# A change to a kernel

A Trainium2 kernel in raw Bass. Each change is traced through the code before it is run; then its result is given, and at the end why.

## The inputs

From the reference program:

~~~python
D_MODEL = 1024
BATCH = 1
SEQ = 512
DEPTH = 1
DEC_BATCH = 8
DEC_SEQ = 4
PAST_LEN = 4096
PAGE_SIZE = 128
S5_WIDTH = D_MODEL // 2
S5_GROUP = 16
S5_GROUPS = S5_WIDTH // S5_GROUP
S5_STATE = 64
CONV_WIDTH = D_MODEL // 2
CONV_K = 31
N_MEM = 256
XA_HEADS = 4
XA_HEAD_DIM = D_MODEL // 8
XA_WIDTH = XA_HEADS * XA_HEAD_DIM
N_BRANCH = 3
IN_WIDTH = S5_WIDTH + 2 * CONV_WIDTH + XA_WIDTH + N_BRANCH * D_MODEL
PEER_HEADS = 8
PEER_NKEYS = 128
PEER_N_EXPERTS = PEER_NKEYS * PEER_NKEYS
PEER_KEY_DIM = D_MODEL // 4
PEER_HALF = PEER_KEY_DIM // 2
PEER_TOPK = 16
PEER_BLOCK = 256
RMS_EPS = 1e-6
LN_EPS = 1e-5
kernel_name = 'hybrid_s5_conformer_memxattn_peer_step'
~~~

The reference program's inputs, by name, type and shape:

~~~text
x_prompt: float32 [1, 512, 1024]
x_sample: float32 [8, 4, 1024]
mem_prompt: float32 [1, 256, 1024]
state_ssm_re: float32 [1, 8, 32, 64]
state_ssm_im: float32 [1, 8, 32, 64]
state_conv: float32 [1, 8, 30, 512]
cache_mem_k: float32 [1, 8, 256, 4, 128]
cache_mem_v: float32 [1, 8, 256, 4, 128]
norm1_g: float32 [1, 1024]
w_in: float32 [1, 1024, 5120]
b_in: float32 [1, 5120]
s5_log_dt: float32 [1, 32]
s5_a_re: float32 [1, 32, 64]
s5_a_im: float32 [1, 32, 64]
s5_b_re: float32 [1, 32, 64, 16]
s5_b_im: float32 [1, 32, 64, 16]
s5_c_re: float32 [1, 32, 16, 64]
s5_c_im: float32 [1, 32, 16, 64]
s5_d: float32 [1, 32, 16]
s5_glu_w: float32 [1, 512, 512]
s5_glu_b: float32 [1, 512]
w_s5_proj: float32 [1, 512, 1024]
conv_dw_w: float32 [1, 31, 512]
conv_dw_b: float32 [1, 512]
conv_ln_g: float32 [1, 512]
conv_ln_b: float32 [1, 512]
w_conv_proj: float32 [1, 512, 1024]
mem_norm_g: float32 [1, 1024]
w_mem_k: float32 [1, 1024, 512]
w_mem_v: float32 [1, 1024, 512]
w_xa_proj: float32 [1, 512, 1024]
w_out: float32 [1, 1024, 1024]
norm2_g: float32 [1, 1024]
peer_w_q: float32 [1, 1024, 2048]
peer_sub_keys: float32 [1, 2, 128, 128]
peer_u: float32 [1, 16384, 1024]
peer_v: float32 [1, 16384, 1024]
final_norm_g: float32 [1024]
~~~

## The kernel

This version passes the check below. Parts that the changes do not touch are left out, as marked.

~~~python
from contextlib import ExitStack
import concourse.bass as bass
from concourse import mybir
F32 = mybir.dt.float32
I32 = mybir.dt.int32
U32 = mybir.dt.uint32
ALU = mybir.AluOpType
ACT = mybir.ActivationFunctionType
AX = mybir.AxisListType
P = 128
D = 1024
KD = D // P
HALF = 512 // P
SEQ, NB, NT = 512, 8, 4
# ... lines 15 to 25 left out
MEM = 256
PH = 8
TOPK = 16
TILES = SEQ // P
RMS_EPS, LN_EPS = 1e-6, 1e-5
PI = 3.141592653589793
TWO_PI_HI = 6.28125
# ... lines 33 to 38 stand in the diff
    COLS[_name] = (_at, _n)
    _at += _n
N_CONST = _at
N_S5 = 3 * G + 4 * G * CG
JOBS = (["ssm", "ssx"] + [f"k{c}" for c in range(4)] + ["v"]
        + [f"{a}{c}" for c in range(4) for a in ("ag", "ai")]
        + [f"u{c}" for c in range(4)]
# ... lines 46 to 53 left out
JOB_NUMBER = {n: i for i, n in enumerate(JOBS)}
GATE0 = len(JOBS)
_after = _after_jobs = GATE0 + 4 * LOOP_JOBS
TAIL = [f"o{c}" for c in range(8)] + ["ss2"] + [f"{a}{t}" for t in range(5) for a in ("xt", "ht")]
# ... lines 58 to 60 left out
ROUTE0 = _after + len(TAIL)
# ... lines 62 to 64 left out
WS = 6
# ... lines 66 to 71 left out
LOADED_BEFORE = {n: JOB_NUMBER["v" if LOADS[i - WS][0] == "v" else LOADS[i - WS]]
# ... lines 73 to 75 left out
def hybrid_step(nc, a, o):
    ctx = ExitStack()
    with ctx:
        def sem(name):
            return ctx.enter_context(nc.semaphore(name))
        arena = ctx.enter_context(nc.sbuf_tensor("arena", [P, 52992], F32))
        pairs = [ctx.enter_context(nc.psum_tensor(f"pair{i}", [P, 2, 512], F32)) for i in range(4)]
        ubuf = nc.dram_tensor("ubuf", [G * CG, TOK], F32, kind="Internal").ap()
        ybuf = nc.dram_tensor("ybuf", [G * CG, TOK], F32, kind="Internal").ap()
        def at(start, *shape):
            n = 1
            for x in shape:
                n *= x
            v = arena[:, start:start + n]
            names = "abcd"[:len(shape)]
            if len(shape) > 1:
                v = v.rearrange(f"p ({' '.join(names)}) -> p {' '.join(names)}",
                                **{x: s for x, s in zip(names[1:], shape[1:])})
            return v
        wring = at(0, WS, 1024)
# ... lines 96 to 106 left out
        Y = at(R + 14336 + 4160, G, NC)
        Ys = at(R + 14336 + 4160 + 2048, G, NB)
        h2T = at(R + 14336, KD, TOK)
        U = at(R + 22016, G, NC)
# ... lines 111 to 148 left out
        xbT = at(6144, KD, 5 * P)
        h2 = at(11264, 5, D)
# ... lines 151 to 157 left out
        xb = at(44320, 5, D)
        expert = at(49440, 5 * PH, TOPK).bitcast(U32)
        gate = at(50080, 5 * PH, TOPK)
# ... lines 161 to 165 left out
        idx_s = at(Q0 + 128, 32).bitcast(U32)
        gate_s = at(Q0 + 160, 32)
        fold = at(Q0 + 192, 32)
        esum, ers = at(Q0 + 224, 1), at(Q0 + 225, 1)
        fss, frs = at(Q0 + 226, 1), at(Q0 + 227, 1)
        iota16 = at(Q0 + 228, TOPK)
        qbuf = at(4096, 2, 5 * P)
        cand = at(5376, 16, 16)
        eq = at(5632, 16, 16)
        tv = at(5888, 2, TOPK)
        tif = at(5920, 2, TOPK)
        tiu = at(5952, 2, TOPK).bitcast(U32)
        cv = at(5984, TOPK)
        ciu = at(6000, TOPK).bitcast(U32)
        hlu = at(6016, 2, TOPK).bitcast(U32)
# ... lines 181 to 188 stand in the diff
            s = COLS[name][0] + i
            return const[:, s:s + n]
        consts_in, s5_in, x_in, mem_in, h0_in = (sem(n) for n in ("consts_in", "s5_in", "x_in", "mem_in", "h0_in"))
        w_in = [sem(f"w_in{i}") for i in range(WS)]
        full = [sem(f"full{i}") for i in range(4)]
        free = [sem(f"free{i}") for i in range(4)]
        made = sem("made")
        pool_step, dve_step, conv_step, scan_step, route_step = (sem(n) for n in (
            "pool_step", "dve_step", "conv_step", "scan_step", "route_step"))
        msq_ok, xsq_ok, rms_ok, m_ok, n_ok = (sem(n) for n in ("msq_ok", "xsq_ok", "rms_ok", "m_ok", "n_ok"))
        epad_ok, s5_scan_in = sem("epad_ok"), sem("s5_functions_ok")
        ain_zero, ain_ok, conv_out, mem_out, state_out = (sem(n) for n in (
            "ain_history_in", "ain_ok", "conv_out", "mem_out", "state_out"))
        t_zero, t_in = sem("t_zero"), sem("t_in")
        us_zero, ubuf_ok, u_ok, scan_ok, ybuf_ok, y_in = (sem(n) for n in (
            "us_zero", "ubuf_ok", "u_in_chunks", "scan_ok", "ybuf_ok", "y_in"))
        max_ok, p_ok = sem("max_ok"), sem("p_ok")
        cin = [sem(f"cache_in{i}") for i in range(3)]
        c_used = [sem(f"cache_used{i}") for i in range(3)]
        zz_ok, zg_ok, lnx_ok, lsq_ok, lr_ok, cact_ok = (sem(n) for n in (
# ... lines 209 to 215 stand in the diff
            "u_used", "v_used", "gel_ok", "w_ok", "idxv_ok", "diag_ok"))
        slot_free = sem("slot_free")
        acc_step, acc_ok, fsq_ok, fms_ok, frt_ok, yt_ok, yt_out = (sem(n) for n in (
            "acc_step", "acc_ok", "fsq_ok", "fms_ok", "frt_ok", "yt_ok", "yt_out"))
        block = ctx.enter_context(nc.Block())
        def pair(name):
            return pairs[JOB[name][0]]
        def filled(eng, name):
            p, n = JOB[name]
            eng.wait_ge(full[p], n + 1)
            return pairs[p]
        def emptied(eng, name):
            p, n = JOB[name]
# ... lines 229 to 234 stand in the diff
            return p[:, :, 0:HT]
        def halves(v):
            return v.rearrange("p (a b) -> p a b", a=2)
        def utq(j):
            v = ut[:, j, :]
            return (v[:, 0:SEQ].rearrange("p (j c) -> p j c", j=L),
                    v[:, SEQ:].rearrange("p (t b) -> p t b", t=NT))
        def finish_act(act, t, rows):
# ... lines 243 to 249 stand in the diff
        def _(sp):
            sp.dma_start(s5p, a["s5_pack"]).then_inc(s5_in, 16)
            sp.dma_start(memT, a["mem_t"]).then_inc(mem_in, 16)
            sp.dma_start(const, a["consts"]).then_inc(consts_in, 16)
            sp.dma_start(nT, a["x_t"]).then_inc(x_in, 16)
            def load(name, src, k=KD):
                s, n = LOAD[name]
                if n:
                    before = LOADED_BEFORE[name]
                    sp.wait_ge(full[before % 4], before // 4 + 1)
                sp.dma_start(wring[:, s, 0:k * P], src).then_inc(w_in[s], 16)
# ... lines 261 to 264 left out
            sp.dma_start(h0.rearrange("p a b c -> p (a b c)"), a["h0"]).then_inc(h0_in, 16)
            for j in range(4):
                load(f"ag{j}", a["w_in"][8 + j])
                load(f"ai{j}", a["w_in"][4 + j])
            for j in range(4):
                load(f"u{j}", a["w_in"][j])
# ... lines 271 to 273 left out
            for n in range(2 * NB):
                if n >= 3:
                    sp.wait_ge(c_used[n % 3], n // 3)
                src = a["cache_k"][n] if n < NB else a["cache_v"][n - NB]
                sp.dma_start(cring[:, n % 3, :], src).then_inc(cin[n % 3], 16)
            for j in range(4):
                load(f"glu{j}", a["glu_w"][j], HALF)
            with sp.Fori(0, 4) as i:
                for r in range(2):
                    for b in range(6):
                        n = WGATE0 + 6 * r + b
                        s = n % WS
                        job = GATE0 + 6 * r + b - 6
                        sp.wait_ge(full[job % 4], job // 4 + 1 + 3 * i)
                        if b < 3:
                            sp.dma_start(wring[:, s, :], a["w_in"][bass.ds(16 + 8 * b + r + 2 * i, 1)]
                                         .rearrange("a p n -> (a p) n")).then_inc(w_in[s], 16)
                        else:
                            sp.dma_start(wring[:, s, 0:512], a["proj"][b - 3][bass.ds(r + 2 * i, 1)]
                                         .rearrange("a p n -> (a p) n")).then_inc(w_in[s], 16)
            for j in range(8):
                load(f"o{j}", a["w_out"][j])
                if j == 3:
                    sp.wait_ge(zz_ok, 4)
                    sp.wait_ge(state_out, 32)
                    sp.dma_start(h2T, a["x_t"]).then_inc(x2_in, 16)
            for b in range(4):
                before = JOB_NUMBER[f"o{b + 2}"]
                sp.wait_ge(full[before % 4], before // 4 + 1)
# ... lines 303 to 314 stand in the diff
                rows = P if t < TILES else NB * NT
                sp.dma_start(o["y"][t * P:t * P + rows, :], ytile[0:rows, :]).then_inc(yt_out, 16)
            sp.wait_ge(yt_out, 16 * (TILES + 1))
            sp.wait_ge(conv_out, 16 * (1 + HALF))
            sp.wait_ge(mem_out, 32)
            sp.wait_ge(state_out, 32)
        def loads_before_route(s):
            return (WROUTE0 - s + WS - 1) // WS
        @block.gpsimd
        def _(pool):
# ... lines 325 to 383 left out
            def gather_u(n, par):
                pool.wait_ge(routed, n + 1)
                for j in range(TOPK):
                    first = isinstance(n, int) and n == 0 and j < RING
                    if not first:
                        pool.wait_ge(u_used, TOPK * n + (j - RING + 1))
                        pool.sem_inc(slot_free, 1)
                    pool.indirect_dma_start(uring[:, j % RING, :], None, a["peer_u"],
                                            bass.IndirectOffsetOnAxis(ap=idx_u[:, par, j:j + 1], axis=0)
                                            ).then_inc(u_in[j % RING], 16)
            def gather_v(n, par):
                pool.wait_ge(idxv_ok, n + 1)
                for j in range(TOPK):
                    first = isinstance(n, int) and n == 0 and j < RING
                    if not first:
                        pool.wait_ge(v_used, TOPK * n + (j - RING + 1))
                        pool.sem_inc(slot_free, 1)
                    pool.indirect_dma_start(vring[:, j % RING, :], None, a["peer_v"],
                                            bass.IndirectOffsetOnAxis(ap=idx_v[:, par, j:j + 1], axis=0)
# ... lines 403 to 430 stand in the diff
                                        bass.IndirectOffsetOnAxis(ap=idx_s[:, j:j + 1], axis=0)
                                        ).then_inc(v_in[j % RING], 16)
        @block.tensor
        def _(pe):
            def begin(name):
                p, n = JOB[name]
                if n:
                    pe.wait_ge(free[p], n)
                return pairs[p]
            def loaded(name):
                s, n = LOAD[name]
                pe.wait_ge(w_in[s], 16 * (n + 1))
                return wring[:, s, :].rearrange("p (k m) -> p k m", m=P)
            def product(ps, w, rhs, k, step=True):
                for j in range(k):
                    for h in range(2):
                        mm = pe.matmul(ps[:, h, 0:HT], w[:, j, :], rhs[:, j, h * HT:(h + 1) * HT],
                                       start=(j == 0), stop=(j == k - 1))
                return mm
            def weighted(name, rhs, k=KD):
                w = loaded(name)
                ps = begin(name)
                product(ps, w, rhs, k).then_inc(full[JOB[name][0]], 1)
# ... lines 454 to 458 left out
            mm.then_inc(full[0], 1)
# ... lines 460 to 465 left out
            mm.then_inc(full[1], 1)
            pe.wait_ge(m_ok, KD)
            for j in range(4):
# ... lines 469 to 472 left out
                mm.then_inc(full[JOB[f"k{j}"][0]], 1)
# ... lines 474 to 480 left out
            mm.then_inc(full[JOB["v"][0]], 1)
            pe.wait_ge(n_ok, KD)
# ... lines 483 to 493 left out
            mm.then_inc(full[JOB["T"][0]], 1)
            for b in range(4):
# ... lines 496 to 498 left out
                mm.then_inc(full[JOB[f"ET{b}"][0]], 1)
# ... lines 500 to 502 left out
            for e in range(2):
                for h in range(2):
# ... lines 505 to 508 left out
                    mm.then_inc(full[JOB[f"z{e}{h}"][0]], 1)
            for j in range(4):
                weighted(f"q{j}", nT)
            def channel_sums(name, src):
# ... lines 513 to 519 left out
                mm.then_inc(full[JOB[name][0]], 1)
# ... lines 521 to 564 left out
            mm.then_inc(full[JOB["ys"][0]], 1)
# ... lines 566 to 568 left out
            mm.then_inc(full[JOB["zs"][0]], 1)
            pe.wait_ge(scan_ok, 1)
            for h in range(2):
# ... lines 572 to 576 left out
                mm.then_inc(full[JOB[f"y{h}"][0]], 1)
# ... lines 578 to 588 left out
            mm.then_inc(full[JOB["ss_s"][0]], 1)
            pe.wait_ge(full[JOB["ss_s"][0]], JOB["ss_s"][1] + 1)
# ... lines 591 to 595 left out
            mm.then_inc(full[JOB["ss_t"][0]], 1)
# ... lines 597 to 600 left out
            mm.then_inc(full[JOB["ss_p"][0]], 1)
# ... lines 602 to 614 left out
            mm.then_inc(full[JOB["ss_o"][0]], 1)
# ... lines 616 to 622 left out
            with pe.Fori(0, 4) as i:
                for r in range(2):
                    for b in range(6):
                        job, ld = GATE0 + 6 * r + b, WGATE0 + 6 * r + b
                        p, s = job % 4, ld % WS
                        pe.wait_ge(w_in[s], 16 * (ld // WS + 1) + 32 * i)
                        pe.wait_ge(free[p], job // 4 + 3 * i)
                        w = wring[:, s, :].rearrange("p (k m) -> p k m", m=P)
                        mm = product(pairs[p], w, nT if b < 3 else (zg, cact, qT)[b - 3], KD if b < 3 else HALF)
                        mm.then_inc(full[p], 1)
            pe.wait_ge(merged_ok, 2 * KD)
# ... lines 634 to 636 left out
            for k in range(KD):
                pe.wait_ge(h2sq_ok, k + 1)
                for h in range(2):
                    mm = pe.matmul(ps[:, h, 0:HT], ones, h2sq[:, k, h * HT:(h + 1) * HT],
                                   start=(k == 0), stop=(k == KD - 1))
            mm.then_inc(full[JOB["ss2"][0]], 1)
            pe.wait_ge(xbT_ok, KD)
            for t in range(TILES + 1):
                ps = flat(begin(f"xt{t}"), 1024)
                for k in range(KD):
                    mm = pe.transpose(ps[:, k * P:(k + 1) * P], xbT[:, k, t * P:(t + 1) * P], ident)
                mm.then_inc(full[JOB[f"xt{t}"][0]], 1)
                ps = flat(begin(f"ht{t}"), 1024)
                rows = P if t < TILES else NB * NT
                for k in range(KD):
# ... lines 652 to 680 stand in the diff
                    for h in range(2):
                        mm = pe.matmul(pairs[par][:, h, :], diag[:, j % RING, :],
# ... lines 683 to 697 stand in the diff
                for h in range(2):
                    mm = pe.matmul(pairs[0][0:32, h, :], diag[:, j % RING, 0:32],
                                   vring[:, j % RING, h * 512:(h + 1) * 512], start=(j == 0), stop=(j == 31))
                mm.then_inc(v_used, 1)
        @block.scalar
        def _(act):
            act.wait_ge(mem_in, 16)
            for k in range(KD):
                act.activation(msq[:, k, :], memT[:, k, :], ACT.Square).then_inc(msq_ok, 1)
            act.wait_ge(x_in, 16)
            for k in range(KD):
                act.activation(xsq[:, k, :], nT[:, k, :], ACT.Square).then_inc(xsq_ok, 1)
# ... lines 710 to 725 left out
            act.activation(vm.rearrange("p a b -> p (a b)"), flat(ps, 1024), ACT.Copy).then_inc(drained("v"), 1)
# ... lines 727 to 769 left out
            for j in range(HALF):
# ... lines 771 to 774 left out
                act.activation(lsq[:, j, :], cact[:, j, :], ACT.Square).then_inc(lsq_ok, 1)
            scale = float(P) ** -0.5
            for t in range(TILES):
                ps = flat(filled(act, f"as{t}"), 1024).rearrange("p (h m) -> p h m", h=HEADS)
                act.wait_ge(max_ok, t + 1)
                for h in range(HEADS):
                    ins = act.activation(Pm[:, h, :], ps[:, h, :], ACT.Exp, bias=nmx[:, h:h + 1], scale=scale,
                                         accum_out=asum[:, h:h + 1])
                ins.then_inc(drained(f"as{t}"), 1)
# ... lines 784 to 818 left out
            with act.Fori(0, 4) as i:
                for r in range(2):
                    for b in range(3):
                        job = GATE0 + 6 * r + b
                        act.wait_ge(full[job % 4], job // 4 + 1 + 3 * i)
                        act.wait_ge(merged_ok, 2 * r + 4 * i)
                        act.activation(halves(gsg[:, r, b, :]), two(pairs[job % 4]), ACT.Sigmoid,
                                       bias=const[:, bass.ds(16 + 8 * b + r + 2 * i, 1)]
                                       ).then_inc(free[job % 4], 1)
            for k in range(KD):
                emptied(act, f"o{k}")
                act.activation(h2sq[:, k, :], h2T[:, k, :], ACT.Square).then_inc(h2sq_ok, 1)
            emptied(act, "ss2")
            act.activation(h2r, h2r, ACT.Sqrt).then_inc(h2r_ok, 1)
            for t in range(TILES + 1):
                ps = filled(act, f"xt{t}")
                act.activation(xb[:, t, :], flat(ps, 1024), ACT.Copy).then_inc(drained(f"xt{t}"), 1)
# ... lines 836 to 847 stand in the diff
                                       ps[:, 1, SEQ - HT:HT].unsqueeze(1).to_broadcast([P, 3, 32]),
# ... lines 849 to 855 stand in the diff
                act.wait_ge(cdiff, n + 1)
                act.activation(ce, cv, ACT.Exp, accum_out=esum).then_inc(cexp, 1)
            def gelu_of(n, par):
                act.wait_ge(u_used, TOPK * n + TOPK)
                act.activation(gel[:, par, :], dots[:, par, :], ACT.Gelu).then_inc(gel_ok, 1)
            def diags(n, lo, hi):
                for j in range(lo, hi):
                    if not (isinstance(n, int) and n == 0 and j < RING):
                        act.wait_ge(v_used, TOPK * n + (j - RING + 1))
# ... lines 865 to 911 stand in the diff
        @block.vector
        def _(dve):
            steps = [0]
            def link(ins):
                steps[0] += 1
                ins.then_inc(dve_step, 1)
                dve.wait_ge(dve_step, steps[0])
            tt, ts, stt = dve.tensor_tensor, dve.tensor_scalar, dve.scalar_tensor_tensor
# ... lines 920 to 997 left out
            ts(mr, ps[:, 0, 0:MEM], 1.0 / D, RMS_EPS, ALU.mult, ALU.add).then_inc(free[0], 1)
# ... lines 999 to 1001 left out
            for k in range(KD):
                stt(memT[:, k, :], memT[:, k, :], c("gm", k), mr, ALU.mult, ALU.mult).then_inc(m_ok, 1)
            ps = filled(dve, "ssx")
            ts(halves(xr), two(ps), 1.0 / D, RMS_EPS, ALU.mult, ALU.add).then_inc(free[1], 1)
# ... lines 1006 to 1060 left out
            for j in range(HALF):
                ins = stt(halves(cact[:, j, :]), two(ps), -1.0 / 512, halves(cact[:, j, :]), ALU.mult, ALU.add)
# ... lines 1063 to 1066 left out
            for t in range(TILES):
# ... lines 1068 to 1073 left out
                if t == 0:
                    ps = filled(dve, "lnv")
                    ts(halves(lrs), two(ps), 1.0 / 512, LN_EPS, ALU.mult, ALU.add).then_inc(drained("lnv"), 1)
                    dve.wait_ge(lr_ok, 1)
                    link(dve.reciprocal(lrs, lrs))
                    for j in range(HALF):
                        stt(cact[:, j, :], cact[:, j, :], c("lg", j), lrs, ALU.mult, ALU.mult).then_inc(lnx_ok, 1)
# ... lines 1081 to 1086 left out
            with dve.Fori(0, NC // 4) as i:
                for r in range(4):
# ... lines 1089 to 1092 left out
                    for e in range(2):
                        ins = tt(dve_t[:, 1, e * G:(e + 1) * G],
                                 flatZ[:, (1 - e) * G:(2 - e) * G, bass.ds(4 * i + r, 1)]
                                 .rearrange("p a b -> p (a b)"), B8[:, e, :], ALU.mult)
                    ins.then_inc(scan_step, 1)
                    dve.wait_ge(scan_step, n + 1 + per * i)
                    tt(dve_t[:, 0, :], dve_t[:, 0, :], dve_t[:, 1, :], ALU.add).then_inc(scan_step, 1)
                    dve.wait_ge(scan_step, n + 2 + per * i)
                    tt(dst, dst, dve_t[:, 0, :], ALU.add).then_inc(scan_step, 1)
# ... lines 1102 to 1104 left out
            for g in range(G):
                ins = stt(Ys[:, g, :], Us[:, g, :], c("d", g), ps[:, 0, NB * g:NB * (g + 1)], ALU.mult, ALU.add)
            ins.then_inc(drained("ys"), 1)
# ... lines 1108 to 1115 left out
            for h in range(2):
                ps = flat(filled(dve, f"y{h}"), 1024).rearrange("p (g n) -> p g n", g=16)
                for g in range(16):
                    ins = stt(Y[:, 16 * h + g, :], U[:, 16 * h + g, :], c("d", 16 * h + g), ps[:, g, :],
                              ALU.mult, ALU.add)
                ins.then_inc(drained(f"y{h}"), 1)
# ... lines 1122 to 1127 left out
            for j in range(HALF):
                p, n = JOB[f"glu{j}"]
                dve.wait_ge(free[p], n + 1)
                tt(zg[:, j, :], zg[:, j, :], zz[:, j, :], ALU.mult).then_inc(zg_ok, 1)
            mflat = merged.rearrange("p k t -> p (k t)")
            with dve.Fori(0, 4) as i:
                for r in range(2):
                    dst = mflat[:, bass.ds((2 * i + r) * TOK, TOK)]
                    for b in range(3):
                        gj, job = GATE0 + 6 * r + b, GATE0 + 6 * r + 3 + b
                        dve.wait_ge(free[gj % 4], gj // 4 + 1 + 3 * i)
                        dve.wait_ge(full[job % 4], job // 4 + 1 + 3 * i)
                        tt(halves(gtmp if b else dst), halves(gsg[:, r, b, :]), two(pairs[job % 4]), ALU.mult
                           ).then_inc(free[job % 4], 1)
                        dve.wait_ge(free[job % 4], job // 4 + 1 + 3 * i)
                        if b:
                            tt(dst, dst, gtmp, ALU.add).then_inc(merged_ok, 1)
                            dve.wait_ge(merged_ok, 2 * r + b + 4 * i)
            dve.wait_ge(x2_in, 16)
            for j in range(8):
                ps = filled(dve, f"o{j}")
                tt(halves(h2T[:, j, :]), two(ps), halves(h2T[:, j, :]), ALU.add).then_inc(drained(f"o{j}"), 1)
            ps = filled(dve, "ss2")
            ts(halves(h2r), two(ps), 1.0 / D, RMS_EPS, ALU.mult, ALU.add).then_inc(drained("ss2"), 1)
            dve.wait_ge(h2r_ok, 1)
            link(dve.reciprocal(h2r, h2r))
            for k in range(KD):
                link(stt(xbT[:, k, 0:TOK], h2T[:, k, :], c("g2", k), h2r, ALU.mult, ALU.mult))
                dve.tensor_copy(xbT[:, k, TOK:].rearrange("p (r t) -> p r t", r=3),
                                xbT[:, k, SEQ:TOK].unsqueeze(1).to_broadcast([P, 3, 32])).then_inc(xbT_ok, 1)
            dve.wait_ge(iota_ok, 1)
            dve.wait_ge(state_out, 32)
            link(dve.tensor_copy(iota16, iota16.bitcast(I32)))
            link(tt(fold, ident[:, 0:32], ident[:, 32:64], ALU.add))
            link(tt(fold, fold, ident[:, 64:96], ALU.add))
# ... lines 1163 to 1169 stand in the diff
                    ins.then_inc(route_step, 1)
# ... lines 1171 to 1178 stand in the diff
                    v = sw[:, s, :]
                    step(dve.max(tv[:, s, 0:8], v))
                    step(dve.max_index(tiu[:, s, 0:8], tv[:, s, 0:8], v))
                    step(dve.match_replace(v, tv[:, s, 0:8], v, NEG))
                    step(dve.max(tv[:, s, 8:16], v))
                    step(dve.max_index(tiu[:, s, 8:16], tv[:, s, 8:16], v))
                step(tt(cand, tv[:, 0, :].unsqueeze(2).to_broadcast([P, 16, 16]),
                        tv[:, 1, :].unsqueeze(1).to_broadcast([P, 16, 16]), ALU.add))
                cf = cand.rearrange("p a b -> p (a b)")
                step(dve.max(cv[:, 0:8], cf))
                step(dve.max_index(ciu[:, 0:8], cv[:, 0:8], cf))
                step(dve.match_replace(cf, cv[:, 0:8], cf, NEG))
                step(dve.max(cv[:, 8:16], cf))
                step(dve.max_index(ciu[:, 8:16], cv[:, 8:16], cf))
                step(ts(hlu[:, 0, :], ciu, 4, None, ALU.logical_shift_right))
                step(ts(hlu[:, 1, :], ciu, 15, None, ALU.bitwise_and))
                step(dve.tensor_copy(hlf, hlu))
# ... lines 1196 to 1202 stand in the diff
                    step(tt(eq, eq, tif[:, s, :].unsqueeze(1).to_broadcast([P, 16, 16]), ALU.mult))
# ... lines 1204 to 1210 stand in the diff
                    dve.tensor_copy(idx_u[:, par, :], i12[:, 0, :]).then_inc(routed, 1)
                    dve.wait_ge(routed, n + 1)
            def dot(n, par, x):
                for j in range(TOPK):
                    dve.wait_ge(u_in[j % RING], 32 * n + 16 * (j // RING + 1))
                    u = uring[:, j % RING, :]
                    dve.tensor_tensor_reduce(u, u, x, 1.0, 0.0, ALU.mult, ALU.add, dots[:, par, j:j + 1]
                                             ).then_inc(u_used, 1)
            def weigh(n, par):
                dve.wait_ge(gel_ok, n + 1)
                w = gatf[:, bass.ds(n * TOPK, TOPK)]
# ... lines 1222 to 1304 stand in the diff
def kernel(x_prompt, x_sample, mem_prompt, state_ssm_re, state_ssm_im, state_conv,
           cache_mem_k, cache_mem_v, norm1_g, w_in, b_in, s5_log_dt, s5_a_re, s5_a_im,
           s5_b_re, s5_b_im, s5_c_re, s5_c_im, s5_d, s5_glu_w, s5_glu_b, w_s5_proj,
           conv_dw_w, conv_dw_b, conv_ln_g, conv_ln_b, w_conv_proj, mem_norm_g,
           w_mem_k, w_mem_v, w_xa_proj, w_out, norm2_g, peer_w_q, peer_sub_keys,
           peer_u, peer_v, final_norm_g):
# ... lines 1311 to 1322 left out
    x = np.concatenate([np.asarray(x_prompt)[0], np.asarray(x_sample).reshape(NB * NT, D)], 0)
    conv_w = np.asarray(conv_dw_w)[0].T.reshape(HALF, P, TAPS).transpose(1, 0, 2).reshape(P, HALF * TAPS)
    keys = np.asarray(peer_sub_keys)[0].transpose(2, 0, 1).reshape(P, 2 * P)
# ... lines 1326 to 1357 left out
    y, sp, ss, cp, cs, mk, mv = (np.asarray(got[f"out_{k}"]) for k, _ in OUTS)
    def rows(v):
# ... lines 1360 to 1367 left out
~~~

## The check

Each version is built for the chip and then run in the instruction-level simulator with its race detector on. The run must end, and the outputs must be finite and agree with the reference within bounds. A version can fail by a data race, a semaphore race, a deadlock, NaN or inf, wrong values, a read of memory that it has not written, or a refusal by the build. The simulator fills memory that was never written with NaN and refuses most reads of bytes that still belong to an earlier tile.

## Change 1, to the kernel above

~~~diff
--- before.py
+++ after.py
@@ -33,6 +33,7 @@
 TWO_PI_LO = 2 * PI - TWO_PI_HI
 NEG = -3.0e38
 RING = 8
+LAG = 2
 COLS, _at = {}, 0
 for _name, _n in (("b_in", 40), ("g1", 8), ("gm", 8), ("g2", 8), ("glu_b", 4), ("cw", 4 * TAPS),
                   ("cb", 4), ("lg", 4), ("lb", 4), ("d", G), ("keys", 256)):
@@ -181,8 +182,6 @@
         hlf = at(6048, 2, TOPK)
         i12 = at(6080, 2, TOPK)
         ce = at(6112, TOPK)
-        xbcur = at(6144, D)
-        acc = at(7168, D)
         ytile = at(8192, D)
         gf = at(9216, D)
         def c(name, i=0, n=1):
@@ -209,7 +208,7 @@
             "zz_ok", "zg_ok", "lnx_ok", "lsq_ok", "lr_ok", "cact_ok"))
         merged_ok, x2_in, h2sq_ok, h2r_ok, xbT_ok, gf_in, iota_ok = (sem(n) for n in (
             "merged_ok", "x2_in", "h2sq_ok", "h2r_ok", "xbT_ok", "gf_in", "iota_ok"))
-        routed, cdiff, cexp, xload = (sem(n) for n in ("routed", "cdiff", "cexp", "xload"))
+        routed, samples_routed, cdiff, cexp = (sem(n) for n in ("routed", "samples_routed", "cdiff", "cexp"))
         u_in = [sem(f"u_in{i}") for i in range(RING)]
         v_in = [sem(f"v_in{i}") for i in range(RING)]
         u_used, v_used, gel_ok, w_ok, idxv_ok, diag_ok = (sem(n) for n in (
@@ -229,6 +228,9 @@
             eng.wait_ge(free[p], n + 1)
         def drained(name):
             return free[JOB[name][0]]
+        def head_job(head, b):
+            p = 2 + b % 2
+            return p, (ROUTE0 - p + 3) // 4 + b // 2 + 2 * head
         def flat(p, n=TOK):
             return p.rearrange("p a b -> p (a b)")[:, 0:n]
         def two(p):
@@ -243,7 +245,7 @@
             act.wait_ge(acc_ok, t + 1)
             if t:
                 act.wait_ge(yt_out, 16 * t)
-            act.activation(ytile[0:rows, :], acc[0:rows, :], ACT.Square, accum_out=fss[0:rows, :]).then_inc(fsq_ok, 1)
+            act.activation(ytile[0:rows, :], h2[0:rows, t, :], ACT.Square, accum_out=fss[0:rows, :]).then_inc(fsq_ok, 1)
             act.wait_ge(fms_ok, t + 1)
             act.activation(frs[0:rows, :], frs[0:rows, :], ACT.Sqrt).then_inc(frt_ok, 1)
         @block.sync
@@ -303,12 +305,12 @@
                 sp.dma_start(wring[:, b, :], a["peer_q"][b]).then_inc(w_in[b], 16)
             with sp.Fori(1, 4) as i:
                 for b in range(4):
-                    job = ROUTE0 + 4 * (b // 2) + b % 2 - 8
-                    sp.wait_ge(full[job % 4], job // 4 + 1 + 2 * i)
+                    p, n = head_job(2 * i + b // 2 - 2, b % 2)
+                    sp.wait_ge(full[p], n + 1)
                     sp.dma_start(wring[:, b, :], a["peer_q"][bass.ds(4 * i + b, 1)]
                                  .rearrange("a p n -> (a p) n")).then_inc(w_in[b], 16)
-            job = ROUTE0 + 31
-            sp.wait_ge(full[job % 4], job // 4 + 1)
+            p, n = head_job(PH - 1, 1)
+            sp.wait_ge(full[p], n + 1)
             sp.dma_start(gf, a["final_g"].partition_broadcast(P)).then_inc(gf_in, 16)
             for t in range(TILES + 1):
                 sp.wait_ge(yt_ok, t + 1)
@@ -403,28 +405,22 @@
                                             ).then_inc(v_in[j % RING], 16)
             gather_u(0, 0)
             gather_u(1, 1)
-            with pool.Fori(1, 4) as i:
-                gather_u(2 * i, 0)
-                gather_u(2 * i + 1, 1)
-            gather_u(8, 0)
-            gather_v(0, 0)
-            gather_u(9, 1)
-            gather_v(1, 1)
-            with pool.Fori(5, 16) as i:
-                gather_u(2 * i, 0)
-                gather_v(2 * i - PH, 0)
-                gather_u(2 * i + 1, 1)
-                gather_v(2 * i + 1 - PH, 1)
-            with pool.Fori(12, 16) as i:
-                gather_v(2 * i, 0)
-                gather_v(2 * i + 1, 1)
+            for n in range(2):
+                gather_u(n + LAG, n)
+                gather_v(n, n)
+            with pool.Fori(2, TILES * PH // 2) as i:
+                for r in range(2):
+                    gather_u(2 * i + r, r)
+                    gather_v(2 * i + r - LAG, r)
             n = TOPK * TILES * PH
-            pool.wait_ge(routed, TILES * PH + 3)
+            pool.wait_ge(samples_routed, 1)
             for j in range(32):
                 pool.wait_ge(u_used, n + j - RING + 1)
                 pool.indirect_dma_start(uring[:, j % RING, :], None, a["peer_u"],
                                         bass.IndirectOffsetOnAxis(ap=idx_s[:, j:j + 1], axis=0)
                                         ).then_inc(u_in[j % RING], 16)
+            for r in range(2):
+                gather_v(TILES * PH - LAG + r, r)
             for j in range(32):
                 pool.wait_ge(v_used, n + j - RING + 1)
                 pool.indirect_dma_start(vring[:, j % RING, :], None, a["peer_v"],
@@ -652,29 +648,27 @@
                     mm = pe.transpose(ps[0:rows, k * P:(k + 1) * P], h2T[:, k, t * P:t * P + rows], ident)
                 mm.then_inc(full[JOB[f"ht{t}"][0]], 1)
             keys = c("keys", 0, 256).rearrange("p (s k) -> p s k", s=2)
-            with pe.Fori(0, 4) as i:
-                for r in range(2):
-                    for b in range(4):
-                        job = ROUTE0 + 4 * r + b
-                        p = job % 4
-                        pe.wait_ge(free[p], job // 4 + 2 * i)
-                        if b < 2:
-                            s = 2 * r + b
-                            pe.wait_ge(w_in[s], 16 * (loads_before_route(s) + 1) + 16 * i)
-                            w = wring[:, s, :].rearrange("p (k m) -> p k m", m=P)
-                            mm = product(pairs[p], w, xbT, KD)
-                            mm.then_inc(full[p], 1)
-                        else:
-                            qj = job - 2
-                            pe.wait_ge(free[qj % 4], qj // 4 + 1 + 2 * i)
-                            for t in range(TILES + 1):
-                                mm = pe.matmul(flat(pairs[p], 640)[:, t * P:(t + 1) * P],
-                                               qbuf[:, b - 2, t * P:(t + 1) * P], keys[:, b - 2, :],
-                                               start=True, stop=True)
-                            mm.then_inc(full[p], 1)
+            def head_products(i, r):
+                for b in range(4):
+                    p, n = head_job(2 * i + r, b)
+                    pe.wait_ge(free[p], n)
+                    if b < 2:
+                        s = 2 * r + b
+                        pe.wait_ge(w_in[s], 16 * (loads_before_route(s) + 1) + 16 * i)
+                        w = wring[:, s, :].rearrange("p (k m) -> p k m", m=P)
+                        mm = product(pairs[p], w, xbT, KD)
+                        mm.then_inc(full[p], 1)
+                    else:
+                        pq, n = head_job(2 * i + r, b - 2)
+                        pe.wait_ge(free[pq], n + 1)
+                        for t in range(TILES + 1):
+                            mm = pe.matmul(flat(pairs[p], 640)[:, t * P:(t + 1) * P],
+                                           qbuf[:, b - 2, t * P:(t + 1) * P], keys[:, b - 2, :],
+                                           start=True, stop=True)
+                        mm.then_inc(full[p], 1)
             def sum_v(n, par):
                 if not (isinstance(n, int) and n < 2):
-                    pe.wait_ge(acc_step, n)
+                    pe.wait_ge(acc_step, n - 1)
                 for j in range(TOPK):
                     pe.wait_ge(v_in[j % RING], 32 * n + 16 * (j // RING + 1))
                     pe.wait_ge(diag_ok, TOPK * n + j + 1)
@@ -683,15 +677,18 @@
                                        vring[:, j % RING, h * 512:(h + 1) * 512],
                                        start=(j == 0), stop=(j == TOPK - 1))
                     mm.then_inc(v_used, 1)
-            for p in range(4):
-                pe.wait_ge(free[p], (ROUTE0 + 32 - p + 3) // 4)
-            sum_v(0, 0)
-            sum_v(1, 1)
-            with pe.Fori(1, 16) as i:
+            for head in range(4):
+                head_products(head // 2, head % 2)
+            for p in range(2):
+                pe.wait_ge(free[p], (ROUTE0 - p + 3) // 4)
+            for head in range(4, PH):
+                head_products(head // 2, head % 2)
+                sum_v(head - 4, head % 2)
+            with pe.Fori(2, TILES * PH // 2) as i:
                 sum_v(2 * i, 0)
                 sum_v(2 * i + 1, 1)
             n = TOPK * TILES * PH
-            pe.wait_ge(acc_step, TILES * PH)
+            pe.wait_ge(acc_step, TILES * PH - 1)
             for j in range(32):
                 pe.wait_ge(v_in[j % RING], 16 * (2 * TILES * PH + j // RING + 1))
                 pe.wait_ge(diag_ok, n + j + 1)
@@ -836,12 +833,11 @@
                 ps = filled(act, f"ht{t}")
                 rows = P if t < TILES else NB * NT
                 act.activation(h2[0:rows, t, :], flat(ps, 1024)[0:rows, :], ACT.Copy).then_inc(drained(f"ht{t}"), 1)
-            def queries(i, r):
+            def queries(head):
                 for b in range(4):
-                    job = ROUTE0 + 4 * r + b
-                    p = job % 4
+                    p, n = head_job(head, b)
                     ps = pairs[p]
-                    act.wait_ge(full[p], job // 4 + 1 + 2 * i)
+                    act.wait_ge(full[p], n + 1)
                     if b < 2:
                         act.activation(halves(qbuf[:, b, 0:TOK]), two(ps), ACT.Copy)
                         act.activation(qbuf[:, b, TOK:].rearrange("p (r t) -> p r t", r=3),
@@ -849,7 +845,7 @@
                                        ACT.Copy).then_inc(free[p], 1)
                     else:
                         v = sc.rearrange("p (t h) s k -> p t h s k", t=5)
-                        act.activation(v[:, :, bass.ds(2 * i + r, 1), b - 2, :].rearrange("p t h k -> p t (h k)"),
+                        act.activation(v[:, :, head, b - 2, :],
                                        flat(ps, 640).rearrange("p (t k) -> p t k", t=5),
                                        ACT.Copy).then_inc(free[p], 1)
             def exp_of(n):
@@ -865,47 +861,44 @@
                     act.activation(diag[:, j % RING, :], ident, ACT.Copy,
                                    scale=gate.rearrange("p a b -> p (a b)")[:, bass.ds(TOPK * n + j, 1)]
                                    ).then_inc(diag_ok, 1)
+            def step(n, r, first, count=1, head=None):
+                lagging = not (isinstance(n, int) and n < LAG)
+                if lagging:
+                    act.wait_ge(w_ok, n - LAG + 1)
+                    diags(n - LAG, 0, RING)
+                if head is not None:
+                    queries(head)
+                gelu_of(n, r)
+                for x in range(count):
+                    exp_of(first + x)
+                if lagging:
+                    diags(n - LAG, RING, TOPK)
+            for n in range(LAG):
+                queries(n)
+                exp_of(n)
+            for n in range(PH):
+                step(n, n % 2, n + LAG, head=n + LAG if n + LAG < PH else None)
+            for t, first, count in ((1, lambda n: n + LAG, 1), (2, lambda n: 2 * n + LAG - 2 * PH, 2),
+                                    (3, lambda n: n + LAG + PH, 1)):
+                for r in range(2):
+                    step(PH * t + r, r, first(PH * t + r), count)
+                finish_act(act, t - 1, P)
+                with act.Fori(4 * t + 1, 4 * t + 4 - (t == 3)) as i:
+                    for r in range(2):
+                        step(2 * i + r, r, first(2 * i + r), count)
             for r in range(2):
-                queries(0, r)
-                exp_of(r)
-            with act.Fori(1, 4) as i:
-                for r in range(2):
-                    queries(i, r)
-                    gelu_of(2 * i + r - 2, r)
-                    exp_of(2 * i + r)
-            for r in range(2):
-                gelu_of(PH - 2 + r, r)
-                exp_of(PH + r)
-            for t in range(1, TILES):
-                def step(n, r):
-                    act.wait_ge(w_ok, n - PH + 1)
-                    diags(n - PH, 0, RING)
-                    gelu_of(n, r)
-                    exp_of(n + 2)
-                    diags(n - PH, RING, TOPK)
-                if t == 1:
-                    step(PH, 0)
-                    step(PH + 1, 1)
-                with act.Fori(4 * t + (t == 1), 4 * t + 4) as i:
-                    step(2 * i, 0)
-                    step(2 * i + 1, 1)
-                finish_act(act, t - 1, P)
-            with act.Fori(12, 15) as i:
-                for r in range(2):
-                    act.wait_ge(w_ok, 2 * i + r + 1)
-                    diags(2 * i + r, 0, RING)
-                    exp_of(2 * i + r + 10)
-                    diags(2 * i + r, RING, TOPK)
-            act.wait_ge(w_ok, TILES * PH)
-            diags(30, 0, TOPK)
-            diags(31, 0, TOPK)
-            finish_act(act, TILES - 1, P)
+                step(TILES * PH - LAG + r, r, 0, 0)
+            diags(30, 0, RING)
             n = TOPK * TILES * PH
             act.wait_ge(u_used, n + 32)
             act.activation(gel.rearrange("p a b -> p (a b)"), dots.rearrange("p a b -> p (a b)"), ACT.Gelu
                            ).then_inc(gel_ok, 1)
+            diags(30, RING, TOPK)
+            diags(31, 0, TOPK)
             act.wait_ge(w_ok, TILES * PH + 1)
             for j in range(32):
+                if j == RING:
+                    finish_act(act, TILES - 1, P)
                 act.wait_ge(v_used, n + j - RING + 1)
                 act.activation(diag[:, j % RING, 0:32], fold, ACT.Copy, scale=gate_s[:, j:j + 1]).then_inc(diag_ok, 1)
             finish_act(act, TILES, NB * NT)
@@ -1163,7 +1156,7 @@
             link(tt(fold, fold, ident[:, 96:128], ALU.add))
             scf = sc.rearrange("p n s k -> p (n s k)")
             expf, gatf = expert.rearrange("p n k -> p (n k)"), gate.rearrange("p n k -> p (n k)")
-            def route(n, par, head=None, stage=True):
+            def route(n, par, nth, head=None, stage=True):
                 local = [0]
                 def step(ins):
                     local[0] += 1
@@ -1171,8 +1164,8 @@
                     dve.wait_ge(route_step, local[0])
                 if head is not None:
                     for b in (2, 3):
-                        job = ROUTE0 + 4 * head + b
-                        dve.wait_ge(free[job % 4], job // 4 + 1)
+                        p, before = head_job(head, b)
+                        dve.wait_ge(free[p], before + 1)
                 dve.sem_clear(route_step)
                 step(dve.tensor_copy(sw.rearrange("p s k -> p (s k)"), scf[:, bass.ds(n * 2 * P, 2 * P)]))
                 for s in range(2):
@@ -1196,7 +1189,7 @@
                 step(dve.tensor_copy(tif, tiu))
                 step(dve.tensor_copy(i12[:, 0, 0:1], cv[:, 0:1]))
                 ts(cv, cv, i12[:, 0, 0:1], None, ALU.subtract).then_inc(cdiff, 1)
-                dve.wait_ge(cdiff, n + 1)
+                dve.wait_ge(cdiff, nth + 1)
                 for s in range(2):
                     step(tt(eq, hlf[:, s, :].unsqueeze(2).to_broadcast([P, 16, 16]),
                             iota16.unsqueeze(1).to_broadcast([P, 16, 16]), ALU.is_equal))
@@ -1204,7 +1197,7 @@
                     step(dve.tensor_reduce(i12[:, s, :], eq, AX.X, ALU.add))
                 step(stt(i12[:, 0, :], i12[:, 0, :], 128.0, i12[:, 1, :], ALU.mult, ALU.add))
                 step(dve.tensor_copy(expf[:, bass.ds(n * TOPK, TOPK)], i12[:, 0, :]))
-                dve.wait_ge(cexp, n + 1)
+                dve.wait_ge(cexp, nth + 1)
                 step(dve.reciprocal(ers, esum))
                 step(ts(gatf[:, bass.ds(n * TOPK, TOPK)], ce, ers, None, ALU.mult))
                 if stage:
@@ -1222,83 +1215,72 @@
                 tt(w, w, gel[:, par, :], ALU.mult).then_inc(w_ok, 1)
             def stage_v(n, par):
                 dve.tensor_copy(idx_v[:, par, :], expf[:, bass.ds(n * TOPK, TOPK)]).then_inc(idxv_ok, 1)
-            def add_v(n, par):
-                dve.wait_ge(acc_step, n + 1)
+            def add_v(n, par, t):
+                if not (isinstance(n, int) and n == 0):
+                    dve.wait_ge(acc_step, n)
                 dve.wait_ge(v_used, TOPK * n + TOPK)
-                tt(acc, acc, flat(pairs[par], 1024), ALU.add).then_inc(acc_step, 1)
+                tt(h2[:, t, :], h2[:, t, :], flat(pairs[par], 1024), ALU.add).then_inc(acc_step, 1)
             def finish(t, rows):
-                dve.wait_ge(acc_step, min(PH * (t + 1), PH * TILES + 1) + 1)
+                dve.wait_ge(acc_step, min(PH * (t + 1), PH * TILES + 1))
                 dve.sem_inc(acc_ok, 1)
                 dve.wait_ge(fsq_ok, t + 1)
                 ts(frs[0:rows, :], fss[0:rows, :], 1.0 / D, RMS_EPS, ALU.mult, ALU.add).then_inc(fms_ok, 1)
                 dve.wait_ge(frt_ok, t + 1)
                 link(dve.reciprocal(frs[0:rows, :], frs[0:rows, :]))
-                stt(ytile[0:rows, :], acc[0:rows, :], frs[0:rows, 0:1], gf[0:rows, :], ALU.mult, ALU.mult
+                stt(ytile[0:rows, :], h2[0:rows, t, :], frs[0:rows, 0:1], gf[0:rows, :], ALU.mult, ALU.mult
                     ).then_inc(yt_ok, 1)
             for t in range(TILES + 1):
                 emptied(dve, f"ht{t}")
-            route(0, 0, 0)
-            route(1, 1, 1)
-            for i in range(3):
+            for n in range(LAG):
+                route(n, n, n, n)
+            def step(n, r, t, t_lag, nth=None, head=None, sample=None):
+                dot(n, r, xb[:, t, :])
+                if nth is not None:
+                    route(n + LAG, r, nth, head)
+                weigh(n, r)
+                if sample is not None:
+                    route(sample, r, nth + 1, stage=False)
+                if not (isinstance(n, int) and n < LAG):
+                    add_v(n - LAG, r, t_lag)
+                stage_v(n, r)
+            for n in range(PH):
+                step(n, n % 2, 0, 0, n + LAG, n + LAG if n + LAG < PH else None)
+            dve.wait_ge(gf_in, 16)
+            for t, nth, sample in ((1, lambda n: n + LAG, lambda n: None),
+                                   (2, lambda n: 2 * n + LAG - 2 * PH, lambda n: n + 2 * PH),
+                                   (3, lambda n: n + LAG + PH, lambda n: None)):
                 for r in range(2):
-                    dot(2 * i + r, r, xb[:, 0, :])
-                    route(2 * i + r + 2, r, 2 * i + r + 2)
-                    weigh(2 * i + r, r)
-            for r in range(2):
-                dot(6 + r, r, xb[:, 0, :])
-                route(8 + r, r)
-                weigh(6 + r, r)
-            dve.wait_ge(gf_in, 16)
-            dve.wait_ge(w_ok, PH)
-            stage_v(0, 0)
-            stage_v(1, 1)
-            for t in range(1, TILES):
-                if t > 1:
-                    dve.wait_ge(yt_ok, t - 1)
-                ins = dve.tensor_copy(acc, h2[:, t - 1, :])
-                if t == 1:
-                    ins.then_inc(acc_step, 1)
-                dve.tensor_copy(xbcur, xb[:, t, :]).then_inc(xload, 1)
-                dve.wait_ge(xload, t)
-                with dve.Fori(4 * t, 4 * t + 4) as i:
+                    n = PH * t + r
+                    step(n, r, t, t - 1, nth(n), None, sample(n))
+                finish(t - 1, P)
+                with dve.Fori(4 * t + 1, 4 * t + 4 - (t == 3)) as i:
                     for r in range(2):
                         n = 2 * i + r
-                        dot(n, r, xbcur)
-                        route(n + 2, r)
-                        weigh(n, r)
-                        add_v(n - PH, r)
-                        stage_v(n - PH + 2, r)
-                finish(t - 1, P)
-            dve.wait_ge(yt_ok, TILES - 1)
-            dve.tensor_copy(acc, h2[:, TILES - 1, :]).then_inc(xload, 1)
-            dve.wait_ge(xload, TILES)
-            with dve.Fori(12, 15) as i:
-                for r in range(2):
-                    n = 2 * i + r
-                    route(n + 10, r, stage=False)
-                    add_v(n, r)
-                    stage_v(n + 2, r)
-            ef = expf[:, TILES * PH * TOPK:].rearrange("p (j q) -> p j q", q=4)
-            gq = gatf[:, TILES * PH * TOPK:].rearrange("p (j q) -> p j q", q=4)
-            for q in range(4):
-                rows = slice(32 * q, 32 * q + 32)
-                dve.tensor_copy(idx_s[rows, :], ef[rows, :, q])
-                ins = dve.tensor_copy(gate_s[rows, :], gq[rows, :, q])
-            ins.then_inc(routed, 1)
-            dve.wait_ge(routed, TILES * PH + 3)
-            add_v(30, 0)
-            add_v(31, 1)
-            finish(TILES - 1, P)
+                        step(n, r, t, t, nth(n), None, sample(n))
+                if t == 2:
+                    ef = expf[:, TILES * PH * TOPK:].rearrange("p (j q) -> p j q", q=4)
+                    gq = gatf[:, TILES * PH * TOPK:].rearrange("p (j q) -> p j q", q=4)
+                    for q in range(4):
+                        rows = slice(32 * q, 32 * q + 32)
+                        dve.tensor_copy(idx_s[rows, :], ef[rows, :, q])
+                        ins = dve.tensor_copy(gate_s[rows, :], gq[rows, :, q])
+                    ins.then_inc(samples_routed, 1)
+            for r in range(2):
+                step(TILES * PH - LAG + r, r, TILES - 1, TILES - 1)
             for j in range(32):
                 dve.wait_ge(u_in[j % RING], 16 * (2 * TILES * PH + j // RING + 1))
                 u = uring[:, j % RING, :]
                 dve.tensor_tensor_reduce(u, u, xb[:, TILES, :], 1.0, 0.0, ALU.mult, ALU.add,
                                          dots.rearrange("p a b -> p (a b)")[:, j:j + 1]).then_inc(u_used, 1)
             dve.wait_ge(gel_ok, TILES * PH + 1)
+            dve.wait_ge(samples_routed, 1)
             tt(gate_s, gate_s, gel.rearrange("p a b -> p (a b)"), ALU.mult).then_inc(w_ok, 1)
+            for r in range(2):
+                add_v(TILES * PH - LAG + r, r, TILES - 1)
+            finish(TILES - 1, P)
             dve.wait_ge(v_used, TOPK * TILES * PH + 32)
+            tt(h2[0:32, TILES, :], h2[0:32, TILES, :], flat(pairs[0], 1024)[0:32, :], ALU.add).then_inc(acc_step, 1)
             dve.wait_ge(yt_ok, TILES)
-            tt(acc[0:32, :], h2[0:32, TILES, :], flat(pairs[0], 1024)[0:32, :], ALU.add).then_inc(acc_step, 1)
             finish(TILES, NB * NT)
 OUTS = (("y", (TOK, D)), ("ssm_p", (P, G)), ("ssm_s", (P, G, NB)), ("conv_p", (P, HALF, PAD)),
         ("conv_s", (P, HALF, NB, PAD)), ("mem_k", (P, HEADS, MEM)), ("mem_v", (P, 2, 512)))
~~~

### Trace

1. Hunks in diff order.
- Constants: `LAG = 2`.
- Buffers: `xbcur` (6144) and `acc` (7168) go. `ytile` (8192) and `gf` (9216) stay.
- Semaphores: `xload` goes, `samples_routed` comes.
- `head_job`: all route jobs move to pairs 2 and 3.
- `finish_act`: squares `h2[:, t]`.
- SP: `peer_q` and `gf` waits go through `head_job`.
- Pool: V gathers lag U gathers by 2, not 8. Sample U gathers come before V 30 and 31.
- PE: heads unrolled. `sum_v` for 0..3 sits between heads 4..7, on pairs 0 and 1. `acc_step` thresholds drop by one.
- ACT: `queries(head)` and a new `step`.
- DVE: `route` gets `nth`; `add_v` accumulates into `h2`; new `step`, sample routes in tile 2, new tail.

2. `head_job` numbers. `(ROUTE0 - p + 3) // 4` counts the jobs below ROUTE0 on pair p. Each head adds two per pair: b=0 and b=2 on pair 2, b=1 and b=3 on pair 3. PE waits `free[p] >= n`; ACT waits `full[p] >= n + 1` and increments free once per job. Head 0 gives base and base+1, head 7 gives base+14 and base+15. PE, ACT, SP and the `route` waits all use this function, so the counts agree.

3. Weights and `qbuf`. Slot `2*r + b` for head 2i+r is reloaded after `head_job(2*i + b//2 - 2, b % 2)`, the query product that last read it. Can ACT overwrite `qbuf` while keys of the previous head read it? ACT waited on that head's full for b=2 and 3 first. Closed.

4. Overlap with `xbT` (6144 to 11264). `gf` waits for full of head 7 b=1; PE completes matmuls in order, so b=0 is also done. `ytile` is first written in `finish_act(0)`, after ACT has run `queries(7)`, which waited for those products. `cand` through `ce` end at 6128. `h2` (11264 to 16384) starts where `xbT` ends. The offsets of `vring`, `diag` and `uring` are on left-out lines, so their first write cannot be placed against every other buffer.

5. Start-up, traced for a cycle.
- DVE: route 0, route 1; step 0 = dot 0, route 2, weigh 0, stage_v 0; step 1 alike; step 2 = dot 2, route 4, weigh 2, add_v 0, stage_v 2.
- ACT: queries and exp 0, 1; step 0 = queries 2, gelu 0, exp 2; step 2 = `w_ok >= 1`, diags(0, 0..7), queries 4, gelu 2, exp 4, diags(0, 8..15).
- Pool: U0, U1, U2, V0, U3, V1, then U4, V2.
- PE: heads 0..4, sum 0, head 5, sum 1, head 6, sum 2, head 7, sum 3.
U2's last gather needs `u_used` 32+8 = 40, half of dot 2, which DVE reaches after step 1 with no V dependence. V0 follows. Diags(0, 0..7) take no `v_used` wait. Head 4 precedes sum 0 on PE, so queries 4 is served; diags 8..15 then need v_used 1..8 from sum 0, whose V rows are coming. add_v 0 gets v_used 16.

6. Next trips. Does diags(1, 0..7) before queries 5 block? It needs v_used 9 to 16, all from sum 0, and PE runs head 5 after sum 0. Step 4: diags(2, 0..7) needs at most 32, sum 1, which precedes head 6. Step 5: needs 48, sum 2, which waits `acc_step >= 1` and precedes head 7. Every wait points backwards.

7. PSUM. Before sum 0, PE waits free[0] and free[1] for every job below ROUTE0. sum_v(n) waits `acc_step >= n - 1`, reached when add_v(n-2) has read the pair: n=2 needs 1, n=31 needs 30. The sample sum waits 31, add_v(30), the last reader of pair 0. ACT drains only pairs 2 and 3 meanwhile, so the banks differ.

8. `nth`. Tile 0: 2..9. Tile 1: n=8..15 gives 10..17. Tile 2: `2 * n + LAG - 2 * PH` gives 18, 20, ..., 32, with samples 32..39 taking 19, 21, ..., 33. Tile 3: n=24..29 gives 34..39. ACT's `exp_of` sequence is the same 0..39; steps 30 and 31 have count 0. In tile 2, ACT does gelu, exp, exp, and DVE asks for exp, gelu, exp. ACT's gelu needs only the dots, already issued, so no cycle. `routed` is incremented by stage routes alone, in order 0..31.

9. Ring reuse. `idx_u[par]` is rewritten by route n+2 after dot n has seen all of its `u_in`. `idx_v[par]` is rewritten by stage_v(n) after add_v(n-2) waited `TOPK * n + TOPK` for its own n, so those gathers have landed. `gel[par]`: ACT waits w_ok n-1, weigh n-2. `dots[par]`: weigh waits gel_ok before dot n+2.

10. Tile index and finish. Steps 8t and 8t+1 add 8t-2 and 8t-1 into `t - 1`; then `finish(t - 1)` waits acc_step 8t. Later steps add into t. The last values are 32 and 33. `h2` was filled by ACT and `emptied(dve, f"ht{t}")` covers all five. `link` remains outside every Fori.

11. Tail, suspicion: `diags(30, 0, RING)` has no wait for w_ok 31, and `diags(31, 0, TOPK)` none for 32. Is the gate ready? Step 31's `gelu_of` waited u_used 512, from dot 31, which DVE issues after weigh 30. Before diags(31), ACT waited u_used 544, from sample dots after weigh 31. The Trainium skill's ScalarE page does not settle it, but its PSUM and TensorE pages state that VectorE's queue is strict FIFO, and its VectorE page that the next op starts only when the pipe empties, while warning that this does not make a same-engine read-after-write safe. Here the reader is another engine waiting on a later op's completion, with whole instructions between. Passing lines in `queries` rely on exactly this: the first `qbuf` write carries no increment and PE waits only on the second's. The same order covers the sample Gelu overwriting `gel` after weigh 31 read it. It holds under in-order completion; some risk stays with the race detector.

12. Tail cycle check. Sample U gathers need u_used to 536: DVE reaches the sample dots after step 31, whose add_v(29) uses V29, already gathered. V30 and V31 follow. ACT runs diags(30, 0..7) on v_used up to 480, then Gelu giving gel_ok 33, then the other diags. DVE multiplies `gate_s` (w_ok 33), adds 30 and 31, and finishes tile 3. ACT enters `finish_act(3)` at j=8; diags(31) is done, so acc_step 32 is reachable. ACT then resumes the sample diags, and DVE waits v_used 544 afterwards. u_in and v_in thresholds 16*(64 + j//8 + 1) match 64 earlier gathers per slot.

13. `samples_routed` is incremented once, after the four quadrant copies; Pool waits it before `idx_s`, DVE before `gate_s`. `sc` view indexing `v[:, :, head, b - 2, :]` has shape [P, 5, 128], matching the source. GpSimd takes no PSUM operand, and `tt` reads one PSUM input only.

14. Nothing in the printed lines fails. The riskiest access is diags(30)/(31) reading `gate` without `w_ok`, closed by `act.wait_ge(u_used, n + 32)` and step 31's `gelu_of` through in-order VectorE completion. The second is the earlier first write of `vring` and `diag`, whose places are unseen. The forecast is a pass, with a data race as the main alternative.

Verdict before the run: it passes the check (chance of passing: 82 in 100).

### Result

The version passed the check.

## Why change 1 passed

A near version deadlocked:

~~~text
DeadlockException: Deadlock detected!
simulate(): machine quiescent with 25 timeline(s) still parked — deadlock:
  core 0 I-11230: parked on SemWait { wait: SyncWait { sync_type: semaphore, id: 113, ant_name: Some("full2"), wait_mode: sem_ge_reg, wait_value: None, wait_reg: Some("SP_tmp_278") }, receive_overhead_ns: 0 }
  core 0 I-3545: parked on SemWait { wait: SyncWait { sync_type: semaphore, id: 191, ant_name: Some("diag_ok"), wait_mode: sem_ge_imm, wait_value: Some(9), wait_reg: None }, receive_overhead_ns: 29 }
[cut]
~~~

From that version to this one:

~~~diff
--- before.py
+++ after.py
@@ -682,12 +682,7 @@
             for p in range(2):
                 pe.wait_ge(free[p], (ROUTE0 - p + 3) // 4)
-            sum_v(0, 0)
-            head_products(2, 0)
-            sum_v(1, 1)
-            head_products(2, 1)
-            sum_v(2, 0)
-            head_products(3, 0)
-            sum_v(3, 1)
-            head_products(3, 1)
+            for head in range(4, PH):
+                head_products(head // 2, head % 2)
+                sum_v(head - 4, head % 2)
             with pe.Fori(2, TILES * PH // 2) as i:
                 sum_v(2 * i, 0)
~~~

The place that could most easily have broken is PE's interleaving of heads 4 to 7 with `sum_v(0)` to `sum_v(3)`. In ACT's `step(2, ...)`, `diags(0, 0, RING)` gives `diag_ok` 1 to 8. Then `queries(4)` waits for head 4's products on PE, and only afterwards does `diags(0, RING, TOPK)` give 9 to 16.

`sum_v(0)` waits `diag_ok` for `TOPK * n + j + 1`, which is 9 at j=8. PE must therefore issue head 4 before `sum_v(0)`. The loop does so with `head_products(head // 2, head % 2)` ahead of `sum_v(head - 4, head % 2)`.

The near version put `sum_v(0, 0)` ahead of `head_products(2, 0)`, which is head 4. Its message shows an instruction, likely PE's, parked on `diag_ok` with value 9. It also shows an `SP_tmp_278` wait on `full2`, likely SP waiting for a route product that never came. ACT's own park is not in the printed part.

The deciding rule comes from the code: each engine's program blocks at its wait, so PE may not wait for a diagonal that ACT makes only after a product PE has yet to issue. In the kernel before the change, every head's products preceded `sum_v(0, 0)`.

The trace in hindsight. The forecast was right. Step 5 decided it: "Head 4 precedes sum 0 on PE, so queries 4 is served", followed by `diags` 8 to 15. Step 6 carries the same order through heads 5, 6 and 7, and its v_used limits 16, 32 and 48 recount correctly.

Step 11 is incomplete where it says "the next op starts only when the pipe empties": the VectorE page adds that a next op that is not held starts earlier. The pass settles its `gate` doubt for the simulator's race detector only; no run shows the chip.

Step 4's doubt about `vring`, `diag` and `uring` rested on left-out lines; the pass settles it for the simulator.

To carry over. When products and sums are interleaved on PE while ACT splits its diagonals around draining those products, find the first `diag_ok` value made after the drain and check that PE issues the drained product before it waits for that value.
